# A change to a kernel

A Trainium2 kernel in Tile. Each change is traced through the code before it is run; then its result is given, and at the end why.

## The inputs

From the reference program:

~~~python
D_MODEL = 1024
BATCH = 1
SEQ = 512
DEPTH = 2
HEAD_DIM = 64
HA = 8
DIL_PATTERNS = ((128, 1), (512, 4), (2048, 16))
HB = 4
C_CONV = 512
CONV_K = 31
D_FF = 2816
N_BUCKETS = 32
REL_MAX_DIST = 2048
BLK = 128
MIX_W = 512
A_W = HA * HEAD_DIM
B_W = HB * 2 * HEAD_DIM
IN_W = 3 * A_W + 3 * B_W + 2 * C_CONV
N_BRANCH = 3
EPS = 1e-6
NEG = -1e30
kernel_name = "hybrid_gated_dilated_diff_conformer_block"
_drawn_inputs = setup_inputs
def setup_inputs(seed: int = 0) -> dict:
    key = jax.random.key(seed)
    ks = jax.random.split(key, 20)
    def nrm(k, shape, scale):
        return jax.random.normal(k, shape, jnp.float32) * scale
    D = D_MODEL
    return {
        "x": nrm(ks[0], (BATCH, SEQ, D), 1.0),
        "c": nrm(ks[1], (BATCH, D), 1.0),
        "rel_bias": nrm(ks[2], (N_BUCKETS, HA + HB), 0.2),
        "w_ada": nrm(ks[3], (DEPTH, D, 9 * D), 0.5 * D ** -0.5),
        "b_ada": nrm(ks[4], (DEPTH, 9 * D), 0.02),
        "norm_g": 1.0 + nrm(ks[5], (DEPTH, 3, D), 0.02),
        "w_ffn_in": nrm(ks[6], (DEPTH, 2, D, 2 * D_FF), D ** -0.5),
        "w_ffn_out": nrm(ks[7], (DEPTH, 2, D_FF, D), D_FF ** -0.5),
        "w_in": nrm(ks[8], (DEPTH, D, IN_W), D ** -0.5),
        "qk_gain": 1.0 + nrm(ks[9], (DEPTH, 6, HEAD_DIM), 0.02),
        "lambda_vec": nrm(ks[10], (DEPTH, 4, HEAD_DIM), 0.1),
        "subln_g": 1.0 + nrm(ks[11], (DEPTH, 2 * HEAD_DIM), 0.02),
        "conv_w": nrm(ks[12], (DEPTH, CONV_K, C_CONV), CONV_K ** -0.5),
        "conv_b": nrm(ks[13], (DEPTH, C_CONV), 0.02),
        "conv_ln_g": 1.0 + nrm(ks[14], (DEPTH, C_CONV), 0.02),
        "conv_ln_b": nrm(ks[15], (DEPTH, C_CONV), 0.02),
        "w_branch": nrm(ks[16], (DEPTH, N_BRANCH, MIX_W, D), MIX_W ** -0.5),
        "w_gate": nrm(ks[17], (DEPTH, D, N_BRANCH * D), D ** -0.5),
        "b_gate": nrm(ks[18], (DEPTH, N_BRANCH * D), 0.02),
        "w_out": nrm(ks[19], (DEPTH, D, D), D ** -0.5),
    }
def setup_inputs(seed=0):
    import zlib
    import numpy as np
    out = dict(_drawn_inputs(seed))
    spreads = {}
    factors = {'rel_bias': 3.77,
     'norm_g': 7.26,
     'qk_gain': 8.0,
     'lambda_vec': 8.0,
     'subln_g': 35.401,
     'conv_b': 22.649,
     'conv_ln_g': 42.166,
     'conv_ln_b': 42.043,
     'b_gate': 8.0}
    for name, (base, spread) in spreads.items():
        noise = np.random.default_rng([zlib.crc32(name.encode()), seed]).standard_normal(out[name].shape)
        drawn = base * np.exp(spread * noise) if base else spread * noise
        out[name] = __import__('jax').numpy.asarray(drawn.astype(out[name].dtype))
    for name, factor in factors.items():
        out[name] = (out[name] * factor).astype(out[name].dtype)
    return out
~~~

## The kernel

This version passes the check below. Parts that the changes do not touch are left out, as marked.

~~~python
import math
from collections import deque
from contextlib import ExitStack
import numpy as np
import concourse.bacc as _bacc
import concourse.bass as bass
import concourse.tile as tile
from concourse import mybir
from concourse.bass_utils import run_bass_kernel_spmd
from concourse.masks import make_identity
F32 = mybir.dt.float32
F32R = mybir.dt.float32r
I32 = mybir.dt.int32
AF = mybir.ActivationFunctionType
ALU = mybir.AluOpType
AX = mybir.AxisListType
P = 128
T = 512
D = 1024
KD = 8
L = 2
FT = 22
GROUPS = ((0, 8), (8, 16), (16, 22))
ORDER = (1, 2, 6, 7, 5, 3, 4)
HA = 8
HB = 4
NH = HA + HB
TAPS = 31
EPS = 1e-6
NEG = -1e30
HALF = (slice(0, 256), slice(256, 512))
FULL = slice(0, 512)
PO_BADA = 0
PO_NORM = 72
PO_BGATE = 96
PO_CONVW = 120
PO_CONVB = 244
PO_LNG = 248
PO_LNB = 252
PO_QA = 256
PO_KA = 257
PO_QB = 258
PO_KB = 259
PO_SUB = 260
NPAR = 261
PITCH = 768
AHEAD = 2
def t5_bucket(dist):
    d = np.maximum(dist.astype(np.float32), np.float32(1.0))
    large = 16 + (np.log(d / np.float32(16)) / np.float32(math.log(2048 / 16))
                  * np.float32(16)).astype(np.int32)
    return np.where(dist < 16, dist, np.minimum(large, 31))
def distance_tables():
    d = 511 - np.arange(640)
    oh = np.zeros((32, 640), np.float32)
    ok = d >= 0
    oh[t5_bucket(np.maximum(d, 0))[ok], np.nonzero(ok)[0]] = 1.0
    count = np.where(ok, (d <= 128).astype(int) + (d % 4 == 0) + (d % 16 == 0), 0)
    add = np.zeros((NH, 640), np.float32)
    add[:HA] = np.where(count > 0, np.log(np.maximum(count, 1)), NEG).astype(np.float32)
    add[HA:] = np.where(ok, 0.0, NEG).astype(np.float32)
    return oh, add
class Trunk:
    def __init__(self, tc, ctx, io, stop):
# ... lines 65 to 67 left out
        E = ctx.enter_context
        self.cp = E(tc.tile_pool(name="const", bufs=1))
        self.wp = E(tc.tile_pool(name="weights", bufs=1))
        self.ap_ = E(tc.tile_pool(name="acts", bufs=1))
        self.pp = E(tc.tile_pool(name="psum", bufs=1, space=bass.MemoryType.PSUM))
        self.uid = 0
        self.spare = None
        self.ready = False
        self.zspare = None
        self.pairs = {}
        self.keys = self.plan(stop)
        self.quarters = {}
        self.loaded = deque()
    def name(self, s):
        self.uid += 1
        return f"{s}_{self.uid}"
    def t2k(self, s="t"):
        return self.ap_.tile([P, T], F32, tag="t2k", name=self.name(s), bufs=5)
    def t4k(self, shape, dt, s="t"):
        return self.ap_.tile(shape, dt, tag="t4k", name=self.name(s), bufs=10)
    def small(self, n, s="sm", dt=F32):
        return self.ap_.tile([P, n], dt, tag=f"small{n}", name=self.name(s), bufs=5)
    def act_tiles(self, s):
        return (self.ap_.tile([P, 2, T], F32R, tag="ah", name=self.name(s + "h"), bufs=5),
                self.ap_.tile([P, 2, T], F32R, tag="al", name=self.name(s + "l"), bufs=5))
    def act_pair(self, s):
        if self.spare is None:
            h, lo = self.act_tiles(s)
            self.spare = (h[:, 1, :], lo[:, 1, :])
            return h[:, 0, :], lo[:, 0, :]
        got, self.spare = self.spare, None
        return got
    def z4k(self, s):
        t = self.ap_.tile([P, 2 * (T + TAPS - 1)], F32, tag="z", name=self.name(s), bufs=4)
        return t[:, 0:D]
    def bank(self, tag):
        return self.pp.tile([P, T], F32, tag=tag, name=self.name(tag),
                            bufs={"mm": 4, "s": 3, "o": 1}[tag])
    def plan(self, stop):
        n = 0
        for l in range(L):
            for s in range(3):
                n += 1
                if s == 1:
                    for j in range(4):
                        yield from (("u", l, 4 + j), ("u", l, j))
                    for i in range(8):
                        yield from (("qkv", l, i, sub) for sub in range(4))
                    for br in range(3):
                        for d in range(KD):
                            if d % 2 == 0:
                                yield ("branch", l, br, d // 2)
                            yield ("gate", l, br * 8 + d)
                    yield from (("out", l, d) for d in range(KD))
                else:
                    yield from self.ffn_plan(n, l, s // 2)
                if n == stop:
                    return
    def ffn_blocks(self, n):
        plain = 4 if n == 1 else 2
        out = [("plain", m) for m in range(3 if n == 1 else 0, plain)]
        pend = None
        for j in range(plain // 2, FT // 2):
            out.append(("pair", j))
            if pend is not None:
                out.append(("down", pend))
            pend = {GROUPS[0][1]: 0, GROUPS[1][1]: 1}.get(2 * j + 2)
        return out
    def ffn_plan(self, n, l, f):
        if n == 1:
            yield from (("first", k) for k in range(KD))
        blocks = self.ffn_blocks(n)
        early = False
        for (kind, i), nxt in zip(blocks, blocks[1:] + [("end", 0)]):
            if kind == "plain":
                yield ("in", l, f, i, 0)
                yield ("in", l, f, i, 1)
            elif kind == "down":
                yield from (("down", l, f, i, d) for d in range(KD))
            else:
                for p in ORDER:
                    if p == 1 and early:
                        continue
                    if p == 3 and nxt[0] == "pair":
                        yield ("up", l, f, nxt[1], 1)
                    yield ("up", l, f, i, p)
                early = nxt[0] == "pair"
        yield from (("down", l, f, 2, d) for d in range(KD))
    def source(self, key):
        io, kind = self.io, key[0]
        if kind == "first":
            k = key[1]
            return (io["w_plain"][0, 0, 0:3, :, :, k * P:(k + 1) * P]
                    .rearrange("m g p c -> p (m g) c"), 768)
        if kind == "in":
            return io["w_plain"][key[1], key[2], key[3], key[4]], 1024
        if kind == "down":
            g = key[3]
            return io[f"w_down{g}"][key[1], key[2], key[4]], (GROUPS[g][1] - GROUPS[g][0]) * P
        if kind == "qkv":
            return io["w_qkv"][key[1], key[2], :, key[3] * 768:(key[3] + 1) * 768], 768
        if kind == "branch":
            return io["w_branch"][key[1], key[2], key[3]], 1024
        return io["w_" + kind][key[1], key[2]], 1024
    def load(self):
        key = next(self.keys, None)
        if key is None:
            return
        kind = key[0]
        if kind == "up":
            raw, n = self.block(*key[1:]), 1024
        else:
            src, n = self.source(key)
            raw = self.raw()
            r = raw[:, :n]
            if len(src.shape) == 3:
                r = r.rearrange("p (a b) -> p a b", b=src.shape[2])
            self.nc.sync.dma_start(r, src)
        self.loaded.append((key, *self.halves(key, raw, n)))
    def raw(self):
        return self.wp.tile([P, 1024], F32, tag="wraw", name=self.name("wr"), bufs=5)
    def halves(self, key, raw, n):
        nc = self.nc
        kind = key[0]
        hi = self.wp.tile([P, 1024], F32R, tag="whi", name=self.name("wh"), bufs=3)
        lo = self.wp.tile([P, 1024], F32R, tag="wlo", name=self.name("wl"), bufs=3)
        nc.scalar.activation(hi[:, :n], raw[:, :n], AF.Copy)
        second = (kind == "u" and key[2] == 0) or (kind == "in" and key[3:] == (0, 1))
        eng = nc.gpsimd if kind == "first" or second else nc.vector
        eng.tensor_tensor(lo[:, :n], raw[:, :n], hi[:, :n].bitcast(F32), op=ALU.subtract)
        return hi, lo
    def block(self, l, f, j, p):
        sub = self.nc.vector.tensor_tensor
        if p == 1:
            self.pairs[j] = {}
            for q in (11, 21, 12, 22):
# ... lines 204 to 207 left out
        if p == 6:
# ... lines 209 to 211 left out
            sub(b["t2"], b[22], b["t1"], op=ALU.subtract)
        elif p == 7:
            sub(b[12], b[22], b[12], op=ALU.subtract)
        elif p == 4:
            sub(b[21], b[21], b["t2"], op=ALU.subtract)
        return b[{1: 11, 2: 21, 6: "t2", 7: 12, 5: "t1", 3: 22, 4: 21}[p]]
    def weight(self, *key):
        while len(self.loaded) < AHEAD:
            before = len(self.loaded)
            self.load()
            if len(self.loaded) == before:
                break
        got, hi, lo = self.loaded.popleft()
        assert got == key, (got, key)
        return hi, lo
    def split(self, dst, src):
        hi, lo = dst
        self.nc.scalar.activation(hi, src, AF.Copy)
        self.nc.vector.tensor_tensor(lo, src, hi.bitcast(F32), op=ALU.subtract)
    def mm_steps(self, ps, w, wcol, a, start, stop, rng=FULL):
        nc = self.nc
        ah, al = a
        nc.tensor.matmul(ps[:, rng], w[0][:, wcol], ah[:, rng], start=start, stop=False)
        yield
        nc.tensor.matmul(ps[:, rng], w[1][:, wcol], ah[:, rng], start=False, stop=False)
        yield
        nc.tensor.matmul(ps[:, rng], w[0][:, wcol], al[:, rng], start=False, stop=stop)
        yield
    def mm(self, *args):
        for _ in self.mm_steps(*args):
            pass
    def mmk(self, ps, w, acts, ks, first, last, rng=FULL, base=0):
        for k in ks:
            self.mm(ps, w, slice((k - base) * P, (k - base + 1) * P), acts[k],
                    k == first, k == last, rng)
    def rsqrt(self, v, n):
        nc = self.nc
        y = self.small(n, "rs")
        nh = self.small(n, "nh")
        t = self.small(n, "rt")
        nc.vector.tensor_scalar(y.bitcast(I32), v.bitcast(I32), 1, None, op0=ALU.logical_shift_right)
        nc.vector.tensor_scalar(y.bitcast(I32), y.bitcast(I32), -1.0, float(0x5F3759DF),
                                op0=ALU.mult, op1=ALU.add)
        nc.vector.tensor_scalar(nh, v, -0.5, None, op0=ALU.mult)
        if n <= 2:
            for _ in range(3):
# ... lines 258 to 271 left out
    def token_sum(self, tiles, toks, scale, eps):
        nc = self.nc
        po = self.bank("s")
        n = len(toks)
        for c, t in enumerate(toks):
            for j, a in enumerate(tiles):
                nc.tensor.matmul(po[:, c:c + 1], a[:, t * P:(t + 1) * P], self.ones[:, 0:1],
                                 start=j == 0, stop=j == len(tiles) - 1)
        v = self.small(n, "ts")
        nc.vector.tensor_scalar(v, po[:, 0:n], scale, eps, op0=ALU.mult, op1=ALU.add)
        return v
    def token_bcast(self, col, toks):
        pb = self.bank("s")
        for c, t in enumerate(toks):
            self.nc.tensor.matmul(pb[:, t * P:(t + 1) * P], col[:, c:c + 1].to_broadcast([P, P]),
                                  self.ident, start=True, stop=True)
        return pb
    def setup(self):
        nc, io, cp = self.nc, self.io, self.cp
        self.par = cp.tile([P, L, NPAR], F32, name="par")
        row = self.t4k([P, D], F32, "crow")
        nc.scalar.dma_start(row[0:1, :], io["c"])
        nc.scalar.dma_start(self.par[:, 0, :], io["par"][:, 0, :])
        xt = cp.tile([P, KD, T], F32, name="x")
# ... lines 296 to 298 left out
        self.h = [(cp.tile([P, T], F32R, name=f"hh{k}"), cp.tile([P, T], F32R, name=f"hl{k}"))
                  for k in range(KD)]
        self.acc = cp.tile([P, T], F32, name="ssq")
        self.sq7 = cp.tile([P, T], F32, name="sq7")
        self.ident = cp.tile([P, P], F32, name="ident")
        make_identity(nc, self.ident)
        self.ones = cp.tile([P, 2], F32, name="ones")
        nc.vector.memset(self.ones, 1.0)
        self.mod = [cp.tile([P, 72], F32, name=f"mod{l}") for l in range(L)]
        self.shift = [cp.tile([P, 24], F32, name=f"shift{l}") for l in range(L)]
        self.amp = [cp.tile([P, 24], F32, name=f"amp{l}") for l in range(L)]
        self.res = [cp.tile([P, 24], F32, name=f"res{l}") for l in range(L)]
        nc.scalar.activation(row[0:1, :], row[0:1, :], AF.Silu)
        cb = self.t4k([P, D], F32, "cb")
        for a in range(0, D, T):
            ps = self.bank("mm")
            nc.tensor.matmul(ps, self.ones[0:1, 0:1].to_broadcast([1, P]), row[0:1, a:a + T],
                             start=True, stop=True)
# ... lines 317 to 327 left out
    def p(self, l, o, n=1):
        return self.par[:, l, o:o + n]
    def tables(self):
        nc, io, cp = self.nc, self.io, self.cp
        oh = self.t4k([P, 1024], F32, "oh")
        nc.sync.dma_start(oh[:32, 0:640], io["onehot"])
        nc.sync.dma_start(oh[:32, 640:640 + NH], io["rel_bias"])
        rv = self.t4k([P, 1024], F32, "rv")
        nc.sync.dma_start(rv[:NH, 0:640], io["addtab"])
        for a, n in ((0, 512), (512, 128)):
            ps = self.bank("mm")
            nc.tensor.matmul(ps[:NH, 0:n], oh[:32, 640:640 + NH], oh[:32, a:a + n],
                             start=True, stop=True)
            nc.vector.tensor_tensor(rv[:NH, a:a + n], rv[:NH, a:a + n], ps[:NH, 0:n], op=ALU.add)
        nc.sync.dma_start(io["rvec"], rv[:NH, 0:640])
        for h in range(NH):
            b = io["bias"][h, :, 0:640]
            nc.sync.dma_start(bass.AP(tensor=b.tensor, offset=b.offset, ap=[[PITCH + 1, P], [1, 640]]),
                              io["rvec"][h:h + 1, :].to_broadcast([P, 640]))
        lv = self.t4k([P, 1024], F32, "lv")
        nc.sync.dma_start(lv[:, 0:512], bass.AP(tensor=io["lambda_vec"].tensor, offset=0,
                                                ap=[[0, P], [1, 512]]))
# ... lines 350 to 358 left out
        self.neglam = cp.tile([P, L], F32, name="neglam")
        self.gcol = cp.tile([P, L, 3], F32, name="gcol")
        for l in range(L):
# ... lines 362 to 364 left out
            nc.vector.tensor_scalar(self.neglam[:, l:l + 1], self.neglam[:, l:l + 1], -lam_init,
                                    None, op0=ALU.add)
            for j, (o, c) in enumerate(((PO_QA, 0.125), (PO_QB, 0.125), (PO_SUB, 1.0 - lam_init))):
                nc.gpsimd.tensor_scalar(self.gcol[:, l, j:j + 1], self.p(l, o), c, 0.0,
                                        op0=ALU.mult, op1=ALU.add)
    def cond(self):
        nc = self.nc
        cb = self.t4k([P, D], F32, "cb")
        nc.sync.dma_start(cb, bass.AP(tensor=self.io["c"].tensor, offset=0, ap=[[0, P], [1, D]]))
        nc.scalar.activation(cb, cb, AF.Silu)
        return cb
    def ada(self, cb, l, e):
        nc = self.nc
        w = self.z4k("ada") if self.ready else self.t4k([P, D], F32, "ada")
        nc.sync.dma_start(w, self.io["w_ada"][l, e])
        nc.vector.scalar_tensor_tensor(w, w, 1.0, cb, op0=ALU.mult, op1=ALU.mult,
                                       accum_out=self.mod[l][:, e:e + 1])
    def ada_done(self, l, s, kind, ks=(0, KD)):
        nc = self.nc
        a, b = ks
        m0 = (3 * s + kind) * 8
        m = self.mod[l][:, m0 + a:m0 + b]
        o = slice(8 * s + a, 8 * s + b)
        bias = self.p(l, PO_BADA + m0 + a, b - a)
        if kind == 0:
            nc.vector.tensor_tensor(self.shift[l][:, o], m, bias, op=ALU.add)
        elif kind == 1:
            nc.vector.tensor_tensor(m, m, bias, op=ALU.add)
            nc.vector.scalar_tensor_tensor(self.amp[l][:, o], m, 1.0,
                                           self.p(l, PO_NORM + 8 * s + a, b - a),
                                           op0=ALU.add, op1=ALU.mult)
        else:
            nc.vector.tensor_tensor(self.res[l][:, o], m, bias, op=ALU.add)
            if s != 1:
                nc.vector.tensor_scalar(self.res[l][:, o], self.res[l][:, o], 0.5, None, op0=ALU.mult)
    def ada_jobs(self, l, kinds):
        jobs = []
        for s, kind in kinds:
            for k in range(KD):
                jobs.append(lambda cb, s=s, kind=kind, k=k: self.ada(cb, l, (3 * s + kind) * 8 + k))
            last = jobs.pop()
            jobs.append(lambda cb, last=last, s=s, kind=kind: (last(cb), self.ada_done(l, s, kind)))
        return deque(jobs)
    def ssq(self, k, rng):
        nc = self.nc
        if k == 0:
            nc.scalar.activation(self.acc[:, rng], self.x[k][:, rng], AF.Square)
            return
        if k == KD - 1:
            nc.scalar.activation(self.sq7[:, rng], self.x[k][:, rng], AF.Square)
            return
        sq = self.t2k("sq")
        nc.scalar.activation(sq[:, rng], self.x[k][:, rng], AF.Square)
        nc.vector.tensor_tensor(self.acc[:, rng], self.acc[:, rng], sq[:, rng], op=ALU.add)
    def norm_rstd(self, toks):
        v = self.token_sum([self.acc, self.sq7], toks, 1.0 / D, EPS)
        return self.token_bcast(self.rsqrt(v, len(toks)), toks)
    def quarter(self, k, half):
        q = 10 * (half + 1) + k // 4 + 1
        if q not in self.quarters:
            self.quarters[q] = self.z4k("hq")
        return self.quarters[q][:, (k % 4) * 256:(k % 4) * 256 + 256]
    def norm_h(self, l, s, k, pb, rng, between=None):
        nc = self.nc
        hx = self.t2k("hx")
# ... lines 430 to 434 left out
        nc.scalar.activation(hi[:, rng], hx[:, rng], AF.Identity, bias=b)
        if s != 1:
            for half in range(2):
                if rng in (FULL, HALF[half]):
                    nc.scalar.activation(self.quarter(k, half), hx[:, HALF[half]], AF.Identity, bias=b)
        if between:
            between()
        nc.vector.scalar_tensor_tensor(lo[:, rng], hx[:, rng], b, hi[:, rng].bitcast(F32),
                                       op0=ALU.add, op1=ALU.subtract)
    def norm_half(self, l, s, hf):
        pb = self.norm_rstd((2 * hf, 2 * hf + 1))
        for k in range(KD):
            self.norm_h(l, s, k, pb, HALF[hf])
    def residual(self, l, s, d, ps, rng, stats):
        self.nc.vector.scalar_tensor_tensor(self.x[d][:, rng], ps[:, rng],
                                            self.res[l][:, 8 * s + d:8 * s + d + 1],
                                            self.x[d][:, rng], op0=ALU.mult, op1=ALU.add)
        if stats == "norm":
            self.ssq(d, rng)
        elif stats == "out":
            self.nc.sync.dma_start(self.io["out"][:, d, rng], self.x[d][:, rng])
    def tail(self, l, s, unit, acts, ks, base, stats, nxt):
        a, b = ks
        late = b - 1
        w0, w1 = unit(0), unit(1)
        p0, p1 = self.bank("mm"), self.bank("mm")
        self.mmk(p0, w0, acts, range(a, late), a, late, base=base)
        self.mmk(p1, w1, acts, range(a, late), a, late, base=base)
        self.mmk(p0, w0, acts, (late,), a, late, base=base)
        self.residual(l, s, 0, p0, FULL, stats)
        self.mmk(p1, w1, acts, (late,), a, late, base=base)
        self.residual(l, s, 1, p1, FULL, stats)
        whole = KD - 2 if stats else KD
        for d in range(2, whole):
            w = unit(d)
            ps = self.bank("mm")
            self.mmk(ps, w, acts, range(a, b), a, late, base=base)
            self.residual(l, s, d, ps, FULL, stats)
        if whole < KD:
            ws = [unit(d) for d in (6, 7)]
            pss = [self.bank("mm") for _ in ws]
            for hf in range(2):
                for i in range(2):
                    self.mmk(pss[i], ws[i], acts, range(a, b), a, late, HALF[hf], base=base)
                    self.residual(l, s, 6 + i, pss[i], HALF[hf], stats)
                if nxt:
                    nxt(hf)
    def sums(self):
        tt = self.nc.vector.tensor_tensor
        a11, a12, a21, a22 = (self.quarters[q] for q in (11, 12, 21, 22))
        self.S = {}
        def keep(n, t):
            self.S[n] = (self.t4k([P, D], F32R, "sh"), self.t4k([P, D], F32R, "sl"))
            self.split(self.S[n], t)
        tt(a22, a21, a22, op=ALU.add)
        tt(a21, a11, a21, op=ALU.subtract)
        tt(a11, a22, a11, op=ALU.subtract)
        keep(2, a11)
        keep(3, a21)
        keep(1, a22)
        tt(a12, a12, a11, op=ALU.subtract)
        keep(4, a12)
        self.quarters = {}
    def operand(self, p):
        if p in (1, 2, 4):
            k0, c = {1: (0, 0), 2: (4, 0), 4: (4, 256)}[p]
            return [tuple(a[:, c:c + 256] for a in self.h[k0 + k]) for k in range(4)]
        s = self.S[{3: 4, 5: 1, 6: 2, 7: 3}[p]]
        return [tuple(a[:, k * 256:k * 256 + 256] for a in s) for k in range(4)]
    def product(self, l, f, j, p, bank, first):
        nc = self.nc
        w = self.weight("up", l, f, j, p)
        acts = self.operand(p)
        for mi in range(2):
            o = bank[:, mi * 256:mi * 256 + 256]
            for k in range(4):
                c = slice((mi * 4 + k) * P, (mi * 4 + k + 1) * P)
                for x, (a, b) in enumerate(((0, 0), (1, 0), (0, 1))):
                    nc.tensor.matmul(o, w[a][:, c], acts[k][b], start=first and (mi, k, x) == (0, 0, 0),
                                     stop=(k, x) == (3, 2), skip_group_check=True)
    def pair(self, l, f, j, st, nxt, acts):
        nc = self.nc
        tt = nc.vector.tensor_tensor
        def run(st, j, p, tag, first=True):
            if first:
                st[p] = self.bank(tag)
            self.product(l, f, j, p, st[p], first)
        def snap(name):
            st[name] = self.t2k(name)
            nc.scalar.activation(st[name], st[1], AF.Copy)
        def more(p):
            self.product(l, f, j, p, st[1], False)
        if 1 not in st:
            run(st, j, 1, "mm")
        snap("c11")
        run(st, j, 2, "s")
        tt(st["c11"], st["c11"], st[2], op=ALU.add)
        more(6)
        snap("u2")
        run(st, j, 7, "s")
        more(5)
        snap("c22")
        tt(st["c22"], st["c22"], st[7], op=ALU.add)
        later = {}
        if nxt is not None:
            run(later, nxt, 1, "mm")
        more(3)
        self.product(l, f, j, 4, st[7], False)
        act = self.t4k([P, 2, T], F32, "act")
        halves = [act[:, :, h] for h in HALF]
        def two(t):
            return t.rearrange("p (a b) -> p a b", a=2)
        nc.scalar.activation(st["c11"], st["c11"], AF.Silu)
        tt(halves[0], two(st["c11"]), two(st[1]), op=ALU.mult)
        tt(st["u2"], st["u2"], st[7], op=ALU.add)
        nc.scalar.activation(st["u2"], st["u2"], AF.Silu)
        tt(halves[1], two(st["u2"]), two(st["c22"]), op=ALU.mult)
        hi, lo = self.act_tiles("a")
        self.split((hi, lo), act)
        for i in range(2):
            acts[2 * j + i] = (hi[:, i, :], lo[:, i, :])
        return later
    def ffn(self, n, l, f, ada, cb, stats, nxt, first=None):
        nc, io = self.nc, self.io
        s = 2 * f
        acts = {}
        def finish(m, pg, pu):
            sl = self.t2k("sil")
            nc.scalar.activation(sl, pg, AF.Silu)
            nc.vector.tensor_tensor(sl, sl, pu, op=ALU.mult)
            acts[m] = self.act_pair("a")
            self.split(acts[m], sl)
        def unit(g):
            return lambda d: self.weight("down", l, f, g, d)
        def more(k):
            for _ in range(k):
                if ada:
                    ada.popleft()(cb)
        if first:
            banks = [self.bank(t) for t in ("mm", "mm", "mm", "mm", "s", "s")]
            for k in range(KD):
                w = first(k)
                for j in range(6):
                    self.mm(banks[j], w, slice(j * P, (j + 1) * P), self.h[k], k == 0, k == KD - 1)
            for m in range(3):
                finish(m, banks[2 * m], banks[2 * m + 1])
            self.sums()
            self.ready = True
        early = []
        blocks = self.ffn_blocks(n)
        st = {}
        for (kind, i), after in zip(blocks, blocks[1:] + [("end", 0)]):
            if kind == "plain":
                if i == 0:
                    early = self.head(lambda j: self.weight("in", l, f, j // 2, j % 2))
                    self.sums()
                ps = []
                for j in range(2):
                    if early:
                        ps.append(early.pop(0))
                        continue
                    w = self.weight("in", l, f, i, j)
                    ps.append(self.bank("mm"))
                    self.mmk(ps[j], w, self.h, range(KD), 0, KD - 1)
                finish(i, ps[0], ps[1])
                more(2)
            elif kind == "pair":
                st = self.pair(l, f, i, st, after[1] if after[0] == "pair" else None, acts)
                more(2)
            else:
                a, b = GROUPS[i]
                for d in range(KD):
                    w = unit(i)(d)
                    ps = self.bank("mm")
                    self.mmk(ps, w, acts, range(a, b), a, b - 1, base=a)
                    self.residual(l, s, d, ps, FULL, None)
                    more(2)
        more(len(ada or ()))
        self.tail(l, s, unit(2), acts, GROUPS[2], GROUPS[2][0], stats, nxt)
    def head(self, take):
        ws = [take(j) for j in range(3)]
        ps = [self.bank("mm") for _ in ws]
        for k in range(KD):
            for j in range(3):
                self.mm(ps[j], ws[j], slice(k * P, (k + 1) * P), self.h[k], k == 0, k == KD - 1, HALF[0])
        for j in range(3):
            self.mmk(ps[j], ws[j], self.h, range(KD), 0, KD - 1, HALF[1])
        return ps
    def conv_in(self, l):
        nc, io = self.nc, self.io
        self.up = []
        keys = [("u", l, 4 * h + j) for j in range(4) for h in (1, 0)]
        early = self.head(lambda j: self.weight(*keys[j]))
        for j in range(4):
            ps = []
            for key in keys[2 * j:2 * j + 2]:
                if early:
                    ps.append(early.pop(0))
                    continue
                w = self.weight(*key)
                ps.append(self.bank("mm"))
                self.mmk(ps[-1], w, self.h, range(KD), 0, KD - 1)
            p2, p1 = ps
            u = self.ztile("u", True)
            nc.gpsimd.memset(u[:, 0:TAPS - 1], 0.0)
            sg = self.t2k("sg")
            nc.scalar.activation(sg, p2, AF.Sigmoid)
            nc.vector.tensor_tensor(u[:, TAPS - 1:], sg, p1, op=ALU.mult)
            self.up.append(u)
    def ztile(self, s, pad=False):
        n = T + TAPS - 1
        if self.zspare is None:
            t = self.ap_.tile([P, 2 * n], F32, tag="z", name=self.name(s), bufs=4)
            got, self.zspare = t[:, 0:n], t[:, n:2 * n]
        else:
            got, self.zspare = self.zspare, None
        return got if pad else got[:, 0:T]
    def conv(self, l):
        nc = self.nc
        ca = [self.ztile("ca") for _ in range(4)]
        prod = self.acc
        def tap(eng, j, i):
            w = self.p(l, PO_CONVW + j * TAPS + i)
            u = self.up[j][:, i:i + T]
            if i == 0:
                eng.tensor_scalar(ca[j], u, w, self.p(l, PO_CONVB + j), op0=ALU.mult, op1=ALU.add)
            elif eng is nc.vector:
                eng.scalar_tensor_tensor(ca[j], u, w, ca[j], op0=ALU.mult, op1=ALU.add)
            else:
                eng.tensor_scalar(prod, u, w, 0.0, op0=ALU.mult, op1=ALU.add)
                eng.tensor_tensor(ca[j], ca[j], prod, op=ALU.add)
# ... lines 666 to 709 left out
    def project(self, l, i, st):
        nc, io = self.nc, self.io
        ps = [self.bank("mm") for _ in range(4)]
        for sub in range(4):
            if sub == 3:
                st["qk"] = qk = self.t4k([P, 4, 256], F32, "qk")
                st["v"] = v = self.t4k([P, 2, 4, P], F32R, "v")
            w = self.weight("qkv", l, i, sub)
            for t in range(4):
                for kk in range(2):
# ... lines 720 to 739 left out
    def qk_norm(self, l, i, st):
# ... lines 741 to 755 left out
        h0 = 2 * i if i < 4 else HA + i - 4
        st["G"] = g = self.t4k([P, 2, T], F32, "G")
        for j in range(n):
            nc.sync.dma_start(g[:, j, :], io["bias"][h0 + j, :, P - 1:P - 1 + T])
    def qk_transpose(self, l, i, st, which):
# ... lines 761 to 763 left out
        else:
            g = self.p(l, PO_KA if i < 4 else PO_KB)
        pt = self.bank("s")
        for t in range(4):
            nc.tensor.transpose(pt[:, t * P:(t + 1) * P], st["qk"][:, t, which * P:(which + 1) * P],
                                self.ident)
        r = self.t4k([P, 2, T], F32R, "qT")
        nc.scalar.activation(r[:, 0, :], pt, AF.Copy, scale=g)
        nc.vector.scalar_tensor_tensor(r[:, 1, :], pt, g, r[:, 0, :].bitcast(F32),
                                       op0=ALU.mult, op1=ALU.subtract)
        st["qT" if which == 0 else "kT"] = r
    def scores(self, st, parts, gis, n, dens, pull):
# ... lines 776 to 778 left out
        q, k = st["qT"], st["kT"]
        pss = [self.bank("s") for _ in parts]
        for x, (a, b) in enumerate(((0, 0), (0, 1), (1, 0))):
            for part, ps in zip(parts, pss):
# ... lines 783 to 787 left out
        for ps, gi, den in zip(pss, gis, dens):
# ... lines 789 to 795 left out
    def attention(self, l, i, st, ys, pull, before):
        nc = self.nc
        A = i < 4
# ... lines 799 to 801 left out
        def sa(n):
# ... lines 803 to 807 left out
            if A:
                dat[n] = [e0, e1]
                for j, e in enumerate(dat[n]):
                    nc.vector.tensor_scalar(e[:, 0:w], e[:, 0:w], rd[:, j:j + 1], None, op0=ALU.mult)
                return
            nc.vector.tensor_tensor(rd[:, 1:2], rd[:, 1:2], self.neglam[:, l:l + 1], op=ALU.mult)
            nc.vector.tensor_scalar(e1[:, 0:w], e1[:, 0:w], rd[:, 1:2], None, op0=ALU.mult)
            nc.vector.scalar_tensor_tensor(e0[:, 0:w], e0[:, 0:w], rd[:, 0:1], e1[:, 0:w],
                                           op0=ALU.mult, op1=ALU.add)
            dat[n] = [e0]
        def sb(n, x):
            w = (n + 1) * P
            pt = self.bank("s")
            for kb in range(n + 1):
                ks = slice(kb * P, (kb + 1) * P)
                nc.tensor.transpose(pt[:, ks], dat[n][x][:, ks], self.ident)
            if not A:
                r = self.t4k([P, 2, T], F32R, "pT")
                self.split((r[:, 0, 0:w], r[:, 1, 0:w]), pt[:, 0:w])
                dat[n][x] = r
                return
            g = n // 2
            if n % 2 == 0 and x == 0:
                pT[g] = [[self.t4k([P, 2, 2, 256], F32R, "pT") for _ in range(2)] for _ in range(g + 1)]
            qs = slice((n % 2) * P, (n % 2) * P + P)
            for c in range(g + 1):
                m = min(2, n + 1 - 2 * c)
                self.split([r[:, 0:m, x, qs] for r in pT[g][c]],
                           pt[:, c * 256:c * 256 + m * P].rearrange("p (a b) -> p a b", b=P))
        def pv(g):
            o = self.bank("o").rearrange("p (a b) -> p a b", a=2)
            if g == 0:
                st["y"] = self.act_pair("y")
            v = st["v"]
            last = 2 * g + 1
            for kb in range(last + 1):
                r = slice(P if kb == last else 0, 256)
                hi, lo = pT[g][kb // 2]
                for x, (a, b) in enumerate(((0, hi), (1, hi), (0, lo))):
                    nc.tensor.matmul(o[:, :, r], v[:, a, kb, :], b[:, kb % 2, :, r],
                                     start=kb == 0 and x == 0, stop=kb == last and x == 2)
                    pull(min(x, 1))
            for j in range(2):
                hs = slice(j * 64, j * 64 + 64)
                self.split([a[hs, g * 256:g * 256 + 256] for a in st["y"]], o[hs, j, :])
        def sc(n):
            if n % 2 == 0:
                st["o"] = self.bank("o")
            v = st["v"]
            o = st["o"][:, (n % 2) * 256:(n % 2) * 256 + 256]
# ... lines 858 to 884 left out
        def fin2():
            y = st["y"]
            pt = self.bank("s")
            for t in range(4):
                nc.tensor.transpose(pt[:, t * P:(t + 1) * P], y[:, t * P:(t + 1) * P], self.ident)
            a = self.act_pair("y")
            g = self.gcol[:, l, 2:3]
            nc.scalar.activation(a[0], pt, AF.Copy, scale=g)
            nc.vector.scalar_tensor_tensor(a[1], pt, g, a[0].bitcast(F32),
                                           op0=ALU.mult, op1=ALU.subtract)
            ys.append(a)
        base = pull.count
        def pull_to(n):
            pull(max(0, base + n - pull.count))
        self.qk_transpose(l, i, st, 0)
        pull_to(2)
        self.qk_transpose(l, i, st, 1)
        pull_to(16)
        for n, upto in enumerate((24, 29, 48, 65, 77, 96) if A else (22, 40, 53, 63, 86, 108)):
            if n < 4:
                sa(n)
            if n == 0 and before:
                pull(13)
                before()
            if not A:
                pull(12)
            for j in range(2 if A else 1):
                if A and n in (3, 5) and j == 0:
                    pv(n // 2 - 1)
                if not A and 0 <= n - 2 < 4:
                    sc(n - 2)
                if 0 <= n - 1 < 4:
                    left = base + upto - pull.count
                    pull(max(0, left // (4 - j) if A else left - 2))
                    sb(n - 1, j)
            pull_to(upto)
        fin()
        return None if A else fin2
    def gate(self, l, wbr, d, y, bw, c, z, first):
        nc, io = self.nc, self.io
        gw = self.weight("gate", l, wbr * 8 + d)
        pg = self.bank("mm")
        for k in range(KD):
            yield from self.mm_steps(pg, gw, slice(k * P, (k + 1) * P), self.h[k], k == 0, k == KD - 1)
        pb = self.bank("mm")
        for k in range(4):
            yield from self.mm_steps(pb, bw, slice(c + k * P, c + (k + 1) * P), y[k], k == 0, k == 3)
        sg = self.ztile("z") if first else self.t2k("sg")
        nc.scalar.activation(sg, pg, AF.Sigmoid, bias=self.p(l, PO_BGATE + wbr * 8 + d))
        nc.vector.tensor_tensor(sg, sg, pb, op=ALU.mult)
        if first:
            z[d] = sg
        else:
            nc.vector.tensor_tensor(z[d], z[d], sg, op=ALU.add)
    def gates(self, l, wbr, y, z, first):
        for d in range(KD):
            if d % 2 == 0:
                bw = self.weight("branch", l, wbr, d // 2)
            yield from self.gate(l, wbr, d, y, bw, (d % 2) * 512, z, first)
    def mixer(self, l, stats, nxt):
        nc, io = self.nc, self.io
        self.conv_in(l)
        conv = self.conv(l)
        ya, yb, z = [], [], [None] * KD
        sts = [{} for _ in range(8)]
        def stream():
            for i in range(1, 8):
                yield from self.project(l, i, sts[i])
            yield from self.gates(l, 0, ya, z, True)
        filler = stream()
        def pull(n):
            for _ in range(n):
                next(filler, None)
                pull.count += 1
                if pull.count >= pull.due:
                    pull.due = pull.count + next(conv, 1 << 30)
# ... lines 961 to 963 left out
        pull(70)
        late = None
        for i in range(8):
            late = self.attention(l, i, sts[i], ya if i < 4 else yb, pull, late)
# ... lines 968 to 974 left out
        for a, y in zip(yc, self.yc):
            self.split(a, y)
        for _ in self.gates(l, 1, yb, z, False):
            pass
# ... lines 979 to 981 left out
        for d in range(KD):
            zs[d] = self.act_pair("z")
            self.split(zs[d], z[d])
        self.tail(l, 1, lambda d: self.weight("out", l, d), zs, (0, KD), 0, stats, nxt)
    def run(self, stop=6):
        nc, io = self.nc, self.io
        def modulation(k):
            if k < KD:
                if k:
                    self.ada(cb, 0, 8 + k)
                self.ada(cb, 0, k)
                self.ada_done(0, 0, 1, (k, k + 1))
                self.ada_done(0, 0, 0, (k, k + 1))
        def first(k):
            with self.tc.manual_schedule(engines={mybir.EngineType.DVE}):
                self.norm_h(0, 0, k, pb, FULL, lambda: modulation(k + 1))
            return self.weight("first", k)
        with self.tc.manual_schedule(engines={mybir.EngineType.DVE}):
            cb, pb = self.setup()
            modulation(0)
        nc.sync.dma_start(self.par[:, 1, :], io["par"][:, 1, :])
        ada0 = self.ada_jobs(0, [(0, 2), (1, 0), (1, 1), (1, 2), (2, 0), (2, 1), (2, 2)])
        ada1 = self.ada_jobs(1, [(s, k) for s in range(3) for k in range(3)])
        kept = deque()
        while len(ada1) > 40:
            kept.appendleft(ada1.pop())
        jobs = {1: ada0, 3: ada1, 4: kept}
        n = 0
        for l in range(L):
            for s in range(3):
                n += 1
                end = n == stop
                stats = "out" if end else "norm"
                if end:
                    nxt = None
                else:
                    nl, ns = (l, s + 1) if s < 2 else (l + 1, 0)
                    nxt = lambda hf, nl=nl, ns=ns: self.norm_half(nl, ns, hf)
                if s == 1:
                    self.mixer(l, stats, nxt)
                else:
                    if n in (3, 4):
                        cb = self.cond()
                    self.ffn(n, l, s // 2, jobs.get(n), cb, stats, nxt, first if n == 1 else None)
                    if n == 1:
                        self.tables()
                if end:
                    return
def _col(v):
    return v.reshape(-1, P).T
def _layouts(x, c, rel_bias, w_ada, b_ada, norm_g, w_ffn_in, w_ffn_out, w_in, qk_gain,
             lambda_vec, subln_g, conv_w, conv_b, conv_ln_g, conv_ln_b, w_branch, w_gate,
             b_gate, w_out):
    A = np.ascontiguousarray
# ... lines 1036 to 1044 left out
    wo = w_ffn_out.reshape(L, 2, FT, P, KD, P).transpose(0, 1, 4, 3, 2, 5)
    for g, (a, b) in enumerate(GROUPS):
        f[f"w_down{g}"] = A(wo[:, :, :, :, a:b].reshape(L, 2, KD, P, (b - a) * P))
    w4 = w_in.reshape(L, KD, P, -1)
# ... lines 1049 to 1057 left out
    for l in range(L):
# ... lines 1059 to 1066 left out
        q[:, PO_QA] = np.tile(qk_gain[l, 0], 2)
        q[:, PO_KA] = np.tile(qk_gain[l, 1], 2)
# ... lines 1069 to 1074 left out
def program(arrays, stop=6):
    nc = _bacc.Bacc("TRN2", target_bir_lowering=False, num_devices=1)
    io = {n: nc.dram_tensor(f"in_{n}", a.shape, F32, kind="ExternalInput").ap()
          for n, a in arrays.items()}
    io["out"] = nc.dram_tensor("out_x", [P, KD, T], F32, kind="ExternalOutput").ap()
    with tile.TileContext(nc) as tc, ExitStack() as ctx:
        dp = ctx.enter_context(tc.tile_pool(name="scratch", bufs=1, space=bass.MemoryType.DRAM))
        io["rvec"] = dp.tile([NH, 640], F32, name="rvec")
        io["bias"] = dp.tile([NH, P, PITCH], F32, name="bias")
        Trunk(tc, ctx, io, stop).run(stop)
    return nc
def kernel(**inputs):
    arrays = _layouts(**{n: np.asarray(a) for n, a in inputs.items()})
    nc = program(arrays)
    got = run_bass_kernel_spmd(nc, [{f"in_{n}": a for n, a in arrays.items()}], core_ids=[0])
    o = got.results[0]["out_x"]
    return np.ascontiguousarray(o.transpose(1, 0, 2).reshape(D, T).T)[None]
~~~

## The check

Each version is built for the chip and then run in the instruction-level simulator with its race detector on. The run must end, and the outputs must be finite and agree with the reference within bounds. A version can fail by a data race, a semaphore race, a deadlock, NaN or inf, wrong values, a read of memory that it has not written, or a refusal by the build. The simulator fills memory that was never written with NaN and refuses most reads of bytes that still belong to an earlier tile. Tile gives a tile its slot at its first write; tiles of one tag take their slots in the order in which the code first writes them, while other ready work may be reordered; a deadlock over slots is found when the kernel is built. The race detector takes semaphore waits and drains, with what follows from them, as order. Queue order serves between TensorE's matmuls and transposes, except in the row-tile case below; on another engine it does not order a compute instruction's write after an earlier compute instruction's read, whatever the distance. It also counts as data races, when nothing orders them, two engines on one PSUM bank and 32-partition quadrant, reads included; two matmuls from different row tiles of one tiling mode into one bank and quadrant; and two Pool instructions in which different Q7 cores both read or both write the same 16 partitions, the cores being counted from each operand's start partition. A wait on an engine's compute instruction covers its earlier compute instructions. Most reads of SBUF or PSUM bytes last written under another tensor's name are refused, padding included.

## Change 1, to the kernel above

~~~diff
--- before.py
+++ after.py
@@ -143,13 +143,15 @@
                 yield ("in", l, f, i, 0)
                 yield ("in", l, f, i, 1)
             elif kind == "down":
-                yield from (("down", l, f, i, d) for d in range(KD))
+                yield from (("down", l, f, i, d) for d in range(1, KD))
             else:
                 for p in ORDER:
                     if p == 1 and early:
                         continue
                     if p == 3 and nxt[0] == "pair":
                         yield ("up", l, f, nxt[1], 1)
+                    elif p == 3 and nxt[0] == "down":
+                        yield ("down", l, f, nxt[1], 0)
                     yield ("up", l, f, i, p)
                 early = nxt[0] == "pair"
         yield from (("down", l, f, 2, d) for d in range(KD))
@@ -482,24 +484,23 @@
     def sums(self):
         tt = self.nc.vector.tensor_tensor
         a11, a12, a21, a22 = (self.quarters[q] for q in (11, 12, 21, 22))
-        self.S = {}
-        def keep(n, t):
-            self.S[n] = (self.t4k([P, D], F32R, "sh"), self.t4k([P, D], F32R, "sl"))
-            self.split(self.S[n], t)
         tt(a22, a21, a22, op=ALU.add)
         tt(a21, a11, a21, op=ALU.subtract)
         tt(a11, a22, a11, op=ALU.subtract)
-        keep(2, a11)
-        keep(3, a21)
-        keep(1, a22)
         tt(a12, a12, a11, op=ALU.subtract)
-        keep(4, a12)
+        self.whole = {1: a22, 2: a11, 3: a21, 4: a12}
+        self.S = {}
         self.quarters = {}
+    def summed(self, n):
+        if n not in self.S:
+            self.S[n] = (self.t4k([P, D], F32R, "sh"), self.t4k([P, D], F32R, "sl"))
+            self.split(self.S[n], self.whole[n])
+        return self.S[n]
     def operand(self, p):
         if p in (1, 2, 4):
             k0, c = {1: (0, 0), 2: (4, 0), 4: (4, 256)}[p]
             return [tuple(a[:, c:c + 256] for a in self.h[k0 + k]) for k in range(4)]
-        s = self.S[{3: 4, 5: 1, 6: 2, 7: 3}[p]]
+        s = self.summed({3: 4, 5: 1, 6: 2, 7: 3}[p])
         return [tuple(a[:, k * 256:k * 256 + 256] for a in s) for k in range(4)]
     def product(self, l, f, j, p, bank, first):
         nc = self.nc
@@ -512,7 +513,7 @@
                 for x, (a, b) in enumerate(((0, 0), (1, 0), (0, 1))):
                     nc.tensor.matmul(o, w[a][:, c], acts[k][b], start=first and (mi, k, x) == (0, 0, 0),
                                      stop=(k, x) == (3, 2), skip_group_check=True)
-    def pair(self, l, f, j, st, nxt, acts):
+    def pair(self, l, f, j, st, nxt, acts, between):
         nc = self.nc
         tt = nc.vector.tensor_tensor
         def run(st, j, p, tag, first=True):
@@ -538,6 +539,8 @@
         later = {}
         if nxt is not None:
             run(later, nxt, 1, "mm")
+        elif between:
+            between()
         more(3)
         self.product(l, f, j, 4, st[7], False)
         act = self.t4k([P, 2, T], F32, "act")
@@ -554,6 +557,12 @@
         for i in range(2):
             acts[2 * j + i] = (hi[:, i, :], lo[:, i, :])
         return later
+    def down(self, l, f, g, d, acts):
+        a, b = GROUPS[g]
+        w = self.weight("down", l, f, g, d)
+        ps = self.bank("mm")
+        self.mmk(ps, w, acts, range(a, b), a, b - 1, base=a)
+        self.residual(l, 2 * f, d, ps, FULL, None)
     def ffn(self, n, l, f, ada, cb, stats, nxt, first=None):
         nc, io = self.nc, self.io
         s = 2 * f
@@ -597,17 +606,17 @@
                     ps.append(self.bank("mm"))
                     self.mmk(ps[j], w, self.h, range(KD), 0, KD - 1)
                 finish(i, ps[0], ps[1])
+                if first:
+                    more(4)
+            elif kind == "pair":
+                down = (lambda g=after[1]: self.down(l, f, g, 0, acts)) if after[0] == "down" else None
+                st = self.pair(l, f, i, st, after[1] if after[0] == "pair" else None, acts, down)
+                if first or i > 2:
+                    more(2 if first else 1)
+            else:
                 more(2)
-            elif kind == "pair":
-                st = self.pair(l, f, i, st, after[1] if after[0] == "pair" else None, acts)
-                more(2)
-            else:
-                a, b = GROUPS[i]
-                for d in range(KD):
-                    w = unit(i)(d)
-                    ps = self.bank("mm")
-                    self.mmk(ps, w, acts, range(a, b), a, b - 1, base=a)
-                    self.residual(l, s, d, ps, FULL, None)
+                for d in range(1, KD):
+                    self.down(l, f, i, d, acts)
                     more(2)
         more(len(ada or ()))
         self.tail(l, s, unit(2), acts, GROUPS[2], GROUPS[2][0], stats, nxt)
~~~

### Trace

1. The diff, hunk by hunk.
 - `ffn_plan`: key `("down", l, f, g, 0)` moves in front of `("up", ..., 3)` of the pair preceding a down block. The down block yields d = 1..7. This touches tags `wraw`, `whi` and `wlo`.
 - `sums`: the four splits leave, and `self.whole` keeps the four `z` tiles.
 - `summed`/`operand`: each split runs on first use (tag `t4k`, two tiles each).
 - `pair`: takes `between`, called before `more(3)` when there is no next pair.
 - `down`: a new method, one `mm` bank and one residual.
 - `ffn`: the counts of ada jobs change, and the down block loops over 1..7.

2. Block list. For n = 1, `plain = 4`, so the list is plain 3, pairs 2, 3, 4, down 0, pairs 5, 6, 7, 8, down 1, pairs 9, 10. For n = 3, 4, 6 it is plain 0, 1, pairs 1, 2, 3, 4, down 0, then the same. A down block therefore always follows pair 4 or pair 8, and the last item is a pair with `("end", 0)` after it.

3. Does the weight order match `assert got == key`? The plan for pair 4 gives (1 already taken) 2, 6, 7, 5, down 0, 3, 4, then down 1..7. The code runs `run(st, j, 2, "s")`, `more(6)`, `run(st, j, 7, "s")`, `more(5)`, `between()`, `more(3)`, product 4, then `for d in range(1, KD)`. These are equal. After it `early` is False, so pair 5 yields key 1. `later` is `{}`, so `if 1 not in st` runs product 1. For pair 10 both sides insert nothing. The final group 2 still has d = 0..7. Closed.

4. Are the acts there for the early down? Down 0 inside pair 4 reads `acts[0..7]`. In n = 1 these come from `finish` for 0..3 and pairs 2, 3 for 4..7; in the others from plain 0, 1 and pairs 1..3. Down 1 inside pair 8 reads 8..15 from pairs 4..7. The slice `(k - base) * P` with base a reaches 8 * 128 = 1024, the loaded width. `ah`/`al` have five slots: four pairs of group 0 plus pair 4's tile, written after `between()`. The remaining seven downs precede pair 5's tile. Closed.

5. Is `res` written before the early residual reads it? The first eight jobs of `ada0` are kind (0, 2), the eighth with `ada_done`. Before `between()` of pair 4 the code pops 4 (plain 3), 2 (pair 2) and 2 (pair 3), which is exactly 8. The residual with d = 0 reads `res[0][:, 0:1]`, and `ada_done` is traced before it. For n = 3 it reads `res[0]` at s = 2; all 56 jobs drained in n = 1 through `more(len(ada or ()))`. For n = 4, `res[1]` at s = 0 is job 24 of the 40 run in n = 3. For n = 6 the values come from `kept`, the last 32 jobs, drained in n = 4. Closed by the counts.

6. `z` slots: could the delayed splits lock the pool? `bufs=4`, and the four `hq` tiles now live until `summed`. In n = 1 `self.ready = True` is set after `sums()`, so `more(4)` after plain 3 asks for four `z` tiles while all four slots hold `whole`. The first ada DMA cannot get a slot before the split of `a11` in product 6 of pair 2, which is traced later. Does that split depend on the ada work? Its inputs are `a11` and two `t4k` tiles. Product 6 needs `st[1]`, filled by products 1 and 2's pair code, and weights from `whi`/`wlo`. None reads `mod` or `res`. The first reader of `res` is pair 4. The task's rule lets other ready work be reordered around a write without a slot, and `z` order is kept: four `hq`, then ada. The splits free slots in the order S2, S3, S1, S4, before any need for `res`. No cycle.

7. Could the SP queue close a cycle, with an ada DMA placed in front of the `up` loads of pair 2? Such an instruction has no slot until the release is scheduled, so the weight loads, which are ready, go ahead. `manual_schedule` covers only `setup`, `modulation` and `norm_h` on DVE, all traced before `more(4)`. DVE's ada reductions are therefore free to follow the splits. Closed.

8. The other rounds: n = 3 and 4 pop nothing after the plain blocks and nothing for pairs 1 and 2 (`i > 2`). All four S values are made in pair 1, so `z` is free when pair 3 asks. The next `quarter` tiles come in the tail, after all jobs. `quarters = {}` is still reset in `sums`.

9. `t4k`: ten slots. In n = 1 `cb` holds one, S takes eight, `act` one: ten. Products 6, 7, 5, 3 of the first pair make S2, S3, S1, S4 before `act` is written. Next pair's product 1, run early, uses `self.h`. Later `act` tiles reuse the one slot left. No S tile is requested after the first `act`. `tables` and `cond` ask outside this span. Closed.

10. Values of the sums: `a22`, `a21`, `a11` get their final values, then `a12 - a11`; nothing writes them later. The old splits read the same contents, with `keep(2, a11)` matching `2: a11`, and likewise 3, 1, 4. `self.S = {}` in each `sums` prevents stale reuse across feed-forward blocks. The `F32R` hi and the `ALU.subtract` lo are the same `split`, SBUF operands on ACT and DVE. Closed.

11. PSUM in the early down: `st[1]` holds one `mm` bank and `st[7]` one `s` bank; the down's bank is a second `mm` of four. Its `start` lands between products 5 and 3 of the open sum in `st[1]`. The Trainium skill's PSUM page says that the first matmul of a group clears written-bits only in its own 2 KiB bank, so `st[1]` keeps its bits. The `c22` copy is traced earlier, and Tile orders readers and writers of a bank.

12. `wraw`: five slots. The allocation lines of `block` are left out, so its total cannot be formed. The early down asks for one tile at the point where, before another pair, four quarters are asked for. `12` is past its last use once key 7 is split, and the down tile needs nothing from keys 3 or 4. `whi`/`wlo` keep one current, one loaded, one incoming: three. `t2k` holds `c11`, `u2`, `c22`; `residual` with stats None takes none.

13. Weighing: no order, count or value breaks on the printed lines. The riskiest new access is the ada DMA into `z` behind the unsplit `whole` tiles in n = 1. It is closed by `self.split(self.S[n], self.whole[n])`, which depends on no ada result, and by the eight jobs popped before `between()` in pair 4. The residual risk is a build-time slot cycle. The forecast is a pass.

Verdict before the run: it passes the check (chance of passing: 88 in 100).

### Result

The version passed the check. It also gave the right result on a Trainium2 chip.

## Why change 1 passed

A near version read memory that it had not written, or went out of bounds:

~~~text
RuntimeError: Attempt to read data for sbuf tensor res0_113 (id: 35) accessed memory that's uninitialized
~~~

From that version to this one:

~~~diff
--- before.py
+++ after.py
@@ -608,5 +608,5 @@
                 finish(i, ps[0], ps[1])
                 if first:
-                    more(2)
+                    more(4)
             elif kind == "pair":
                 down = (lambda g=after[1]: self.down(l, f, g, 0, acts)) if after[0] == "down" else None
~~~

The fragile point is the first early residual in n = 1. `between()` now runs inside pair 4, before `more(3)`, and its `self.residual(l, 2 * f, d, ps, FULL, None)` reads `self.res[l][:, 8 * s + d:8 * s + d + 1]`, here column 0 of `res[0]`. Only `ada_done` for kind 2 writes that column, and it is bundled into the eighth job of `ada0`.

The code pops 4 jobs after plain 3, 2 after pair 2 and 2 after pair 3. That makes 8, so the write is traced before the read. In the kernel before the change, 2 jobs after plain 3 and 2 after each of pairs 2, 3 and 4 made 8 before the down block.

The near version has `more(2)` in place of `more(4)`. It reaches the early residual with 6 jobs popped; jobs 7 and 8 come only after pair 4 returns. Its message, a read of uninitialized `res0_113`, fits that count, and the differing line is the only one between the versions.

The rule comes from the task's check and the message: bytes must be written before a read. Tile orders accesses to the same bytes as the code traces them, so it cannot bring such a write forward past a read that is traced before it.

Later rounds are safe: the 56 jobs of `ada0` drain in n = 1, the 40 of `ada1` in n = 3 and the 32 of `kept` in n = 4.

The trace in hindsight. Step 5 decided it: 4 + 2 + 2 is exactly the 8 jobs needed before `between()`, and the near version's 6 fail at that read. Step 13 ranks the `z` slots as the riskiest access but also names those eight jobs.

One phrase is false. Step 13 says the split "depends on no ada result". `whole` is built from the quarters that `norm_h` writes after `modulation` has run `ada` and `ada_done`; the split depends on no queued `ada0` job, as step 6 argues. Step 6 is also loose where it says that `st[1]` is filled by products 1 and 2: product 2 goes to `st[2]`, and only product 1 has filled `st[1]` by then. Its conclusion stands.

The pass settles the open doubts about slots: the four `z` requests behind unsplit sums, and `wraw` in step 12, which rested partly on the left-out lines of `block`. The separate chip run gave the right result.

To carry over. When a consumer is moved ahead of the place where queued side jobs are popped, count the pops traced before its new position against the index of the job that writes its operand, in the first round above all.
